# A change to a kernel

A Trainium2 kernel in raw Bass. Each change is traced through the code before it is run; then its result is given, and at the end why.

## The inputs

From the reference program:

~~~python
D_MODEL = 1024
BATCH = 1
SEQ = 256
DEPTH = 4
CHUNK = 64
N_MIXERS = 3
N_A = (DEPTH + 2) // 3
N_B = (DEPTH + 1) // 3
N_C = DEPTH // 3
D_FF = 2816
EPS = 1e-6
NEG_INF = -1e30
HEADS_A = 16
HEAD_DIM_A = D_MODEL // HEADS_A
LEFT_CHUNKS = 8
BAND = (LEFT_CHUNKS + 1) * CHUNK
REL_CLIP = 128
GMLP_CHUNK = 128
D_GATE = D_MODEL
GMLP_GROUPS = 8
GMLP_GROUP_DIM = D_GATE // GMLP_GROUPS
HEADS_C = 8
HEAD_DIM_C = D_MODEL // (2 * HEADS_C)
Q_BLOCK = 128
DEPTH_2 = 2
MEM_LEN = 256
NEG_INF_2 = -1e30
FORCE_SCORE = 1e4
CONV_CH = 512
CONV_WIDTH = 31
NSA_HEADS = 8
NSA_KV_GROUPS = 2
NSA_HEAD_DIM = 64
CMP_BLOCK = 32
CMP_STRIDE = 16
CMP_HIDDEN = 256
SLC_BLOCK = 64
N_SELECT = 16
WINDOW = 512
NSA_QBLOCK = 64
MLA_HEADS = 4
Q_RANK = 384
KV_RANK = 256
QK_NOPE = 128
QK_ROPE = 64
V_DIM = 128
ROPE_THETA = 10000.0
ATTN_QBLOCK = 128
REL_BUCKETS = 32
REL_MAX_DIST = 128
XATTN_HEADS = 4
XATTN_HEAD_DIM = 128
FFN_HIDDEN = -(-8 * D_MODEL // (3 * 256)) * 256
_drawn_inputs = setup_inputs
def setup_inputs(seed=0):
    out = dict(first_inputs(seed))
    for name, value in second_inputs(seed + 1).items():
        if name != "x":
            out[name + "_2"] = value
    return out
def setup_inputs(seed=0):
    import zlib
    import numpy as np
    out = dict(_drawn_inputs(seed))
    spreads = {}
    factors = {'b_ln_g': 3.661,
     'b_ln_b': 3.528,
     'rel_bias_2': 8.0,
     'norm_mix_2': 8.0,
     'norm_xattn_2': 8.0,
     'norm_mem_2': 8.0,
     'norm_ffn_2': 6.562,
     'norm_final_2': 2.704,
     'conv_b_2': 7.538,
     'conv_ln_g_2': 8.0,
     'conv_ln_b_2': 8.0,
     'cmp_pos_k_2': 8.0,
     'cmp_w1_k_2': 4.474,
     'cmp_b1_k_2': 8.0,
     'cmp_w2_k_2': 4.443,
     'cmp_b1_v_2': 8.0,
     'mla_norm_q_2': 8.0,
     'mla_norm_kv_2': 8.0}
    for name, (base, spread) in spreads.items():
        noise = np.random.default_rng([zlib.crc32(name.encode()), seed]).standard_normal(out[name].shape)
        drawn = base * np.exp(spread * noise) if base else spread * noise
        out[name] = jnp.asarray(drawn.astype(out[name].dtype))
    for name, factor in factors.items():
        out[name] = (out[name] * factor).astype(out[name].dtype)
    return out
~~~

## The kernel

This version passes the check below. Parts that the changes do not touch are left out, as marked.

~~~python
import math
from contextlib import ExitStack
import concourse.bass as bass
from concourse import mybir
F32 = mybir.dt.float32
F32R = mybir.dt.float32r
I32 = mybir.dt.int32
ALU = mybir.AluOpType
ACT = mybir.ActivationFunctionType
AX = mybir.AxisListType
P = 128
S = 256
NT = S // P
D = 1024
KD = D // P
DEPTH = 4
DEPTH2 = 2
D_FF = 2816
KF = D_FF // P
GROUPS_F = 1 + (D_FF - 256) // 512
# ... lines 21 to 25 left out
DH = 64
# ... lines 27 to 34 left out
CMP_STRIDE = 16
# ... lines 36 to 40 left out
NOPE = 128
ROPE = 64
# ... lines 43 to 51 left out
RING = 9
LOADS = 6
SLOT = 2048
# ... lines 55 to 57 left out
    def __init__(self, sem, reached, step=1):
        self.sem, self.reached, self.step, self.count = sem, reached, step, 0
    def next(self, key):
        self.count += self.step
        self.reached[key] = self.count
        return self.step
    def also(self, key):
        self.reached[key] = self.count
    def at(self, key):
        return self.reached.get(key, 1)
    def has(self, key):
        return key in self.reached
# ... lines 70 to 72 left out
    def take(self, pe, key):
        i = self.which[self.n % len(self.which)]
        self.n += 1
        if i in self.owner:
            for reader in self.readers:
                if reader.has(self.owner[i]):
                    pe.wait_ge(reader.sem, reader.at(self.owner[i]))
        self.owner[i] = key
        self.taken[key] = i
        return self.tiles[i]
    def of(self, key):
        return self.tiles[self.taken.get(key, 0)]
# ... lines 85 to 87 left out
        while bank in [self.which[(self.n + k) % len(self.which)] for k in range(n)]:
            self.n += 1
class Split:
    def __init__(self, high, low):
        self.high, self.low = high, low
    def __getitem__(self, i):
        return Split(self.high[i], self.low[i])
# ... lines 95 to 101 left out
def weight_chunks(w):
    out = []
    def cols(key, m, c0, n, each=256):
# ... lines 105 to 119 left out
        at = 0
# ... lines 121 to 130 left out
    for i in range(DEPTH):
        ffn(("ff1", i), w["ff1_w_in"][i], w["ff1_w_out"][i])
        kind, j = i % 3, i // 3
# ... lines 134 to 142 left out
    for l in range(DEPTH2):
# ... lines 144 to 156 left out
        for c in range(6):
            halves((*L, "merge", c), w_in, (COL_MERGE + c * 512, 512))
            if c in (1, 2):
                gate = [out.pop() for _ in range(2)][::-1]
# ... lines 161 to 181 left out
def build(nc, w, out, plan, stop=None):
# ... lines 183 to 188 left out
    for n, one in enumerate(whole):
# ... lines 190 to 198 left out
    with ExitStack() as ctx:
        def sb(name, shape, dt=F32):
            return ctx.enter_context(nc.sbuf_tensor("sb_" + name, shape, dt))
        def signal(name, step=1):
            return Signal(ctx.enter_context(nc.semaphore(name)), plan.setdefault(name, {}), step)
        fold = sb("fold", [P, 2, CMP_STRIDE])
        minus_half = sb("minus_half", [P, 16])
        mean_sq = sb("mean_sq", [P, 16])
        rstd = sb("rstd", [P, 16])
        lam = sb("lam", [P, 8])
        ssum = sb("ssum", [P, 8])
        with nc.sbuf_tensor("sb_parts", [P, RING, SLOT], F32R) as parts_of:
            ring_parts = parts_of
        ring = sb("ring", [P, RING, SLOT])
# ... lines 213 to 219 stand in the diff
        o_rows = sb("o_rows", [P, NT, D])
        ident = sb("ident", [P, P])
        gT = sb("gT", [P, 3, P])
        convwT = sb("convwT", [P, 2, P])
        subln = sb("subln", [P, P])
        cosb = sb("cosb", [P, NT, 32])
        sinb = sb("sinb", [P, NT, 32])
        tmp = sb("tmp", [P, 512])
        sc = sb("sc", [P, 3, 2 * S])
        prT = sb("prT", [P, 2, 2 * S])
# ... lines 230 to 235 stand in the diff
        row_factors = sc[:, 1, 0:S]
        diag = sc[:, 0, :].rearrange("p (n m) -> p n m", n=4)
        rtmp = o_rows[:, 0, :].rearrange("p (n m) -> p n m", n=4)
        line_dram = [nc.dram_tensor(f"line_dram{i}", [HEADS_A, 3 * P], F32).ap() for i in range(3)]
        with nc.sbuf_tensor("sb_hidden_high", [P, KF, S], F32R) as hid_high, \
                nc.sbuf_tensor("sb_hidden_low", [P, KF, S], F32R) as hid_low:
# ... lines 242 to 247 stand in the diff
        nmax = sb("nmax", [P, 3, 4])
        used = [0]
        def part(values, pattern=None, **dims):
# ... lines 251 to 254 left out
        used[0] = KF * S * 2
# ... lines 256 to 318 left out
        psum = [ctx.enter_context(nc.psum_tensor(f"bank{i}", [P, 512], F32)) for i in range(8)]
# ... lines 320 to 330 left out
        act_read = signal("act_read")
        dve_read = signal("dve_read")
        squared = signal("squared")
        high_ready = signal("high_ready")
        low_ready = signal("low_ready")
        dve_step = signal("dve_step")
        act_step = signal("act_step")
# ... lines 338 to 343 left out
        rstd_ready = signal("rstd_ready")
# ... lines 345 to 351 left out
        G, SB, TB, YB, SCORES, SUMMED = (Banks(psum, which, owner, taken, readers) for which in
# ... lines 353 to 356 left out
        chunk_end = plan.setdefault("chunk_end", {})
# ... lines 358 to 386 left out
        def gcol(key, k=0):
# ... lines 388 to 401 left out
        stages = []
# ... lines 403 to 415 left out
        def row_factor_of(st, t):
            return rstd[:, 2 + t:3 + t]
# ... lines 418 to 437 left out
        def halves(n, cols=slice(0, SLOT)):
# ... lines 439 to 490 left out
        def settle(eng, ins, sig, key=None):
            ins.then_inc(sig.sem, sig.next(key if key is not None else ("n", sig.count)))
            eng.wait_ge(sig.sem, sig.count)
# ... lines 494 to 584 left out
        def _(pe):
# ... lines 586 to 591 left out
            def mm(o, lhsT, rhs, start, stop):
                return nc.tensor.matmul(o, lhsT, rhs, start=start, stop=stop)
            def split_mm(o, lhsT, rhs, start, stop):
                for n, (a, b) in enumerate(three(lhsT, rhs)):
                    ins = mm(o, a, b, start and n == 0, stop and n == 2)
                return ins
# ... lines 598 to 695 left out
            def rows_gemm(ckeys, key, src, banks=None, before=None):
                if banks is None:
                    banks = [G.take(pe, (key, t)) for t in range(NT)]
# ... lines 699 to 715 left out
            def merged_output(st, ckeys, between):
                banks = []
# ... lines 718 to 737 left out
            def branch_gemm(st, name, n, src, take, between=None, n_high=None):
                L, key = ("l2", st[1]), (st, "y" + name)
                ckeys = [(*L, name, h) for h in range(2)]
                banks = [[take.take(pe, (key, t, h)) for h in range(2)] for t in range(NT)]
# ... lines 742 to 758 left out
            def tiled_output(st, turn_rest, take):
                ckeys = [(st, "out", c, h) for c in range(2) for h in range(2)]
                banks = []
# ... lines 762 to 783 left out
            def wide_gemm(st, ckeys, key, src, between=None, second=None):
                final = key[1] == "y"
                while awaited:
                    pe.wait_ge(dve_read.sem, dve_read.at(awaited.pop(0)))
                banks = [[((SB, TB)[t] if final else G).take(pe, (key, t, h)) for h in range(2)] for t in range(NT)]
                total = 2 * len(ckeys)
                def part_of(t, h, n, kk):
                    k = 2 * n + kk
                    return split_mm(banks[t][h][:, :], src[:, k, t * P:(t + 1) * P],
                                    view(ckeys[n])[:, kk, h * 512:(h + 1) * 512], k == 0, k == total - 1)
                def wait_for(n):
                    if st in ("ff1", "ff2", "ff3"):
                        pe.wait_ge(dve_read.sem, dve_read.at((key[0], "hid", (n + 1) // 2, (n + 1) % 2 if n else 0)))
                    arrived(ckeys[n])
                together = len(ckeys) - 2 if final else len(ckeys)
                for n in range(together):
                    if between and n == 4:
                        between()
                    if second and n == 1:
                        second()
                    wait_for(n)
                    for kk in range(2):
                        for t in range(NT):
                            for h in range(2):
                                ins = part_of(t, h, n, kk)
                    ins.then_inc(matmul_done.sem, matmul_done.next((key, "chunk", ckeys[n])))
                    chunk_end[ckeys[n]] = (key, "chunk", ckeys[n])
                if final:
                    for n in (together, together + 1):
                        wait_for(n)
                        chunk_end[ckeys[n]] = (key, 1, 1)
                    for t in range(NT):
                        for h in range(2):
                            for n in (together, together + 1):
                                for kk in range(2):
                                    if (t, h, n, kk) == (NT - 1, 1, together + 1, 1) and next_tile(key[0]):
                                        next_tile(key[0])()
                                    ins = part_of(t, h, n, kk)
# ... lines 822 to 847 stand in the diff
                for b in range(2 if g else 1):
                    bank = banks.take(pe, (st, "hid", g, b))
                    for c in range(2):
                        for t in range(NT):
                            ins = nc.tensor.transpose(bank[:, c * S + t * P:c * S + (t + 1) * P],
                                                      hid_f[:, t, (2 * b + c) * P:(2 * b + c + 1) * P], ident[:, :])
                    ins.then_inc(transposed.sem, transposed.next((st, "hid", g, b)))
            def attention(st, latent_inputs=None, tail=None, lead=None, lead_at=2):
                groups = groups_of(st)
                banks = {}
# ... lines 858 to 904 left out
            def turned_factors(st, n, c):
                pe.wait_ge(rstd_ready.sem, rstd_ready.at((n, 1)))
                bank = G.take(pe, (st, "factors"))
                for t in range(NT):
                    ins = nc.tensor.transpose(bank[:, t * P:(t + 1) * P], rstd[:, c + t:c + t + 1].broadcast_to([P, P]), ident[:, :])
                ins.then_inc(transposed.sem, transposed.next((st, "factors")))
# ... lines 911 to 947 left out
            def branches(st):
# ... lines 949 to 963 left out
                for c in range(6):
                    banks = None
                    if c in (1, 2):
# ... lines 967 to 969 left out
                        banks = [G.take(pe, ((st, "merge", c), t)) for t in range(NT)]
# ... lines 971 to 988 left out
                        ins.then_inc(matmul_done.sem, matmul_done.next((st, "hid", v)))
                    if c == 3:
                        pe.wait_ge(small_loaded.sem, small_loaded.at(st))
                        pe.wait_ge(act_read.sem, act_read.at((st, "hid", 1)))
# ... lines 993 to 1052 left out
            def memory(st):
                L = ("l2", st[1])
                turned_factors(st, (st, "mem"), 8)
                awaited.extend(((st, "mem"), b) for b in range(KD // 2))
# ... lines 1057 to 1061 left out
                awaited.extend(((st, "norm"), 1, b) for b in range(KD // 2))
# ... lines 1063 to 1074 left out
                for t in range(NT):
                    if t == 1:
                        turned_tile((st, "oT"), 1, o_rows, FOUR, range(2))
                    banks = [(TB, SB)[t].take(pe, ((st, "y"), t, h)) for h in range(2)]
# ... lines 1079 to 1090 left out
            def set_up():
# ... lines 1092 to 1099 left out
                pe.wait_ge(dve_step.sem, dve_step.at("onehot"))
# ... lines 1101 to 1107 left out
        def _(act):
            def copy(o, i, scale=1.0):
                return nc.scalar.activation(o, i, ACT.Copy, scale=scale)
# ... lines 1111 to 1118 left out
            def ahead(key, by=AHEAD):
                while split_to[0] <= min(chunk_index[key] + by, last_chunk):
                    n = split_to[0]
                    split_to[0] += 1
                    if whole[n]:
                        continue
                    act.wait_ge(slot_loaded[n % LOADS].sem, slot_loaded[n % LOADS].at(chunks[n][0]))
                    m = high_after[n]
                    if m is not None:
                        act.wait_ge(matmul_done.sem, matmul_done.at(chunk_end.get(chunks[m][0])))
                    nc.scalar.activation(halves(n, slice(0, filled(n))).high, ring[:, raw_in[n], 0:filled(n)], ACT.Copy) \
                        .then_inc(high_ready.sem, high_ready.next(n))
# ... lines 1131 to 1139 stand in the diff
                for b in range(nk // 2):
                    act.wait_ge(transposed.sem, transposed.at((n, t, b)))
                    for kt in (2 * b, 2 * b + 1):
                        ins = copy(dst.high[:, kt, t * P:(t + 1) * P], turned_norm(n, t, kt), gain(kt))
                    ins.then_inc(act_step.sem, act_step.next((n, t, b)))
            def x_squares(st, t):
                for h in range(2):
                    act.wait_ge(x_ready.sem, x_ready.at((st, t, h)))
                    squares(x[:, t, h * 512:(h + 1) * 512], 4 + 2 * t + h, (norm_after(st), t, h))
            def turn(st):
                follows = norm_after(st)
                plain = bool(follows) and follows != "final" and in_rows(follows[0])
                for t in range(NT):
                    if plain and t == 1 and st not in gain_for:
                        norm_high(follows[0], 0)
                    for h in range(2):
                        if plain and (t, h) == (1, 1) and st in gain_for:
                            norm_high(follows[0], 0)
# ... lines 1158 to 1164 stand in the diff
                        x_squares(st, t)
                if plain:
                    for t in range(NT):
# ... lines 1168 to 1170 left out
            def columns(n, gain, dst, nk=KD):
                for b in range((nk + 1) // 2):
                    act.wait_ge(transposed.sem, transposed.at((n, b)))
                    bank = G.of((n, b))
                    for kt in range(2 * b, min(2 * b + 2, nk)):
                        ins = copy(dst(kt).high, bank[:, (kt % 2) * S:(kt % 2 + 1) * S], gain(kt) if gain else 1.0)
                    ins.then_inc(act_step.sem, act_step.next((n, b)))
            def stage_before_ended(st):
                act.wait_ge(x_ready.sem, x_ready.at((stages[stages.index(st) - 1], NT - 1, 1)))
            def ffn(st):
                norm_high(st, 1)
                for t in range(NT):
                    ahead((st, "first", t))
                    act.wait_ge(matmul_done.sem, matmul_done.at((st, "up", 0, t)))
                    act.wait_ge(rstd_ready.sem, rstd_ready.at(((st, "norm"), t)))
# ... lines 1186 to 1206 stand in the diff
            def hidden_high(st, g):
                for b in range(2 if g else 1):
                    act.wait_ge(transposed.sem, transposed.at((st, "hid", g, b)))
                    k = 2 * (2 * g - 1 + b) if g else 0
                    copy(hidT.high[:, k:k + 2, :], G.of((st, "hid", g, b))[:, :].rearrange("p (c s) -> p c s", c=2)) \
                        .then_inc(act_step.sem, act_step.next((st, "hid", g, b)))
            def head_squares(st, t, b):
                act.wait_ge(dve_read.sem, dve_read.at((st, "o", t, b)))
                for m in range(2):
                    squares_free()
                    c = (2 * b + m) * P
                    ins = nc.scalar.activation(xn[:, 0, 512:640], o_rows[:, t, c:c + P], ACT.Square,
                                               accum_out=ssum[:, 2 * b + m:2 * b + m + 1])
                    ins.then_inc(squared.sem, squared.next((st, "subln", t, b)))
            def attention(st, lead=None):
                groups = groups_of(st)
                differential = st[0] == "mix" and st[1] % 3 == 2
                for i in range(len(groups) + 2):
# ... lines 1225 to 1240 left out
                    if i < len(groups):
# ... lines 1242 to 1244 left out
                        for j, u in enumerate(g["units"]):
# ... lines 1246 to 1248 left out
                            ins = nc.scalar.activation(part_of, part_of, ACT.Exp, scale=-1.0, bias=nmax[:, i % 3, j:j + 1],
                                                       accum_out=sums[:, u["t"], u["col"]:u["col"] + 1])
                            if g["apart"] or j == g["n"] - 1:
                                ins.then_inc(weighed.sem, weighed.next((st, i, j)))
            def mixer(st):
# ... lines 1254 to 1265 left out
                if i % 3 == 1:
# ... lines 1267 to 1272 left out
                    for c in (2, 3, 0, 1):
                        if c == 1:
                            spatial_columns()
                        for t in range(NT):
                            ahead((st, "in", c, t))
                            act.wait_ge(matmul_done.sem, matmul_done.at(((st, "in", c), t)))
                            if c == 2:
                                act.wait_ge(rstd_ready.sem, rstd_ready.at(((st, "norm"), t)))
                            dst = (u_rows if c < 2 else g_rows)[:, t, (c % 2) * 512:(c % 2) * 512 + 512]
# ... lines 1282 to 1285 left out
                else:
                    for c in range(2):
                        ahead((st, "in", 4 + c, 0))
                        act.wait_ge(matmul_done.sem, matmul_done.at(((st, "v", c), 0)))
                        act.wait_ge(rstd_ready.sem, rstd_ready.at(((st, "norm"), 0)))
# ... lines 1291 to 1307 left out
            def branches(st):
# ... lines 1309 to 1336 left out
                for t in range(NT):
                    act.wait_ge(dve_read.sem, dve_read.at(((st, "rest", 1), t)))
                    for n, (c0, c1) in enumerate(((R_CQ, R_CKV), (R_CKV, R_KPE))):
                        squares_free()
                        nc.scalar.activation(junk[:, 0:c1 - c0], rest[:, t, c0:c1], ACT.Square,
                                             accum_out=ssum[:, 2 * n + t:2 * n + t + 1]) \
# ... lines 1343 to 1374 left out
                        act.wait_ge(matmul_done.sem, matmul_done.at((st, "hid", v)))
# ... lines 1376 to 1378 left out
                        ins.then_inc(act_read.sem, act_read.next((st, "hid", v)))
                    if c == 4:
                        columns((st, "latT"), latent_gain(l), lambda k: oT[:, k, :], 5)
                nc.scalar.activation(lam[:, 7:8], lam[:, 6:7], ACT.Silu).then_inc(act_step.sem, act_step.next((st, "silu")))
# ... lines 1383 to 1485 left out
        def _(pool):
            def step(ins, key=None):
                settle(pool, ins, pool_step, key)
            def power(key, c0, n):
                pool.wait_ge(mean_ready.sem, mean_ready.at(key))
                pool.tensor_tensor(rstd[:, c0:c0 + n], mean_sq[:, c0:c0 + n], minus_half[:, 0:n], ALU.pow) \
                    .then_inc(rstd_ready.sem, rstd_ready.next(key))
# ... lines 1493 to 1508 left out
            for st in stages:
                follows = norm_after(st)
                plain = bool(follows) and follows != "final" and in_rows(follows[0])
                kind, i = st
# ... lines 1513 to 1517 left out
                if kind == "mix" and i % 3 == 2:
                    pool.wait_ge(rstd_ready.sem, rstd_ready.count)
                    pool.wait_ge(dve_read.sem, dve_read.at(((st, "norm"), 1, 3)))
# ... lines 1521 to 1527 left out
                if kind == "l2":
                    pool.wait_ge(rstd_ready.sem, rstd_ready.count)
                    pool.wait_ge(dve_read.sem, dve_read.at(((st, "norm"), 1, 3)))
# ... lines 1531 to 1538 left out
                    pool.wait_ge(dve_read.sem, dve_read.at(((st, "conv low"), 1)))
# ... lines 1540 to 1554 left out
        def _(dve):
# ... lines 1556 to 1559 left out
            def ahead(key, by=AHEAD):
                while split_to[0] <= min(chunk_index[key] + by, last_chunk):
                    n = split_to[0]
                    split_to[0] += 1
                    if whole[n]:
                        continue
                    dve.wait_ge(high_ready.sem, high_ready.at(n))
                    both = halves(n, slice(0, filled(n)))
                    V.tensor_tensor(both.low, ring[:, raw_in[n], 0:filled(n)], both.high.bitcast(F32), ALU.subtract) \
                        .then_inc(low_ready.sem, low_ready.next(n))
# ... lines 1570 to 1574 left out
            def mean_of_halves(n, t, c, s0, key, factor=1.0, between=None):
                f2 = factor ** 2
                dve.wait_ge(squared.sem, squared.at((n, t, 0)))
# ... lines 1578 to 1580 left out
                dve.wait_ge(squared.sem, squared.at((n, t, 1)))
                V.scalar_tensor_tensor(mean_sq[:, c:c + 1], ssum[:, s0 + 1:s0 + 2], 1.0 / (D * f2), mean_sq[:, c:c + 1],
                                       ALU.mult, ALU.add).then_inc(mean_ready.sem, mean_ready.next(key))
# ... lines 1584 to 1586 left out
            def row_factor(n, t):
                mean_of_halves(n, t, 2 + t, 4 + 2 * t, (n, t))
                dve.wait_ge(rstd_ready.sem, rstd_ready.at((n, t)))
                V.tensor_scalar(diag[:, t, :], ident[:, :], rstd[:, 2 + t:3 + t], None, ALU.mult) \
                    .then_inc(rows_ready.sem, rows_ready.next((n, t)))
            def turn(st, between=None):
                factor = 1.0 if st[0] == "mix" else 0.5
# ... lines 1594 to 1596 left out
                for t in range(NT):
                    if gkey:
                        n = gain_n[gkey]
                        dve.wait_ge(gain_loaded[n % 2].sem, gain_loaded[n % 2].at(gkey))
# ... lines 1601 to 1608 stand in the diff
                                norm_low(follows[0], 0)
                        mean_of_halves(st, t, t, 2 * t, (st, "post", t), factor, first_half)
                        times_gain(1)
                        if t == 1 and follows and follows != "final" and follows[0][0] != "xattn" and not plain:
                            norm_low(follows[0], 0)
                        dve.wait_ge(rstd_ready.sem, rstd_ready.at((st, "post", t)))
                    if plain and not gkey and t == 1:
                        norm_low(follows[0], 0)
                    for h in range(2):
                        half = slice(h * 512, (h + 1) * 512)
                        bank, key = output(st, t, h)
                        if gkey:
                            dve.wait_ge(dve_read.sem, dve_read.at(key))
                            V.scalar_tensor_tensor(x[:, t, half], xn[:, t, half], rstd[:, t:t + 1], x[:, t, half], ALU.mult, ALU.add) \
# ... lines 1623 to 1629 stand in the diff
                    if not gkey and t == 1 and follows and follows != "final" and follows[0][0] != "xattn" and not plain:
                        norm_low(follows[0], 0)
                    if gkey and t == NT - 1:
# ... lines 1633 to 1635 left out
                    if norm_after(st) == "final":
                        mean_of_halves("final", t, 2 + t, 4 + 2 * t, ("final", t))
                        dve.wait_ge(rstd_ready.sem, rstd_ready.at(("final", t)))
# ... lines 1639 to 1648 left out
            def columns(n, gain, dst, nk=KD):
                for b in range((nk + 1) // 2):
                    dve.wait_ge(act_step.sem, act_step.at((n, b)))
# ... lines 1652 to 1661 left out
                tile_low((st, "norm"), t, lambda kt: gcol(gain_before(st), kt), normed_into(st))
            def tile_low(n, t, gain, dst, nk=KD):
                for b in range(nk // 2):
                    dve.wait_ge(act_step.sem, act_step.at((n, t, b)))
                    for kt in (2 * b, 2 * b + 1):
                        d = dst[:, kt, t * P:(t + 1) * P]
                        if gain:
                            ins = V.scalar_tensor_tensor(d.low, turned_norm(n, t, kt), gain(kt), d.high.bitcast(F32),
                                                         ALU.mult, ALU.subtract)
                        else:
                            ins = V.tensor_tensor(d.low, turned_norm(n, t, kt), d.high.bitcast(F32), ALU.subtract)
                    ins.then_inc(dve_read.sem, dve_read.next((n, t, b)))
            def ffn(st):
                norm_low(st, 1)
                row_mean(st, 1)
# ... lines 1677 to 1704 stand in the diff
            def hidden_low(st, g):
                for b in range(2 if g else 1):
                    dve.wait_ge(act_step.sem, act_step.at((st, "hid", g, b)))
                    k = 2 * (2 * g - 1 + b) if g else 0
                    V.tensor_tensor(hidT.low[:, k:k + 2, :], G.of((st, "hid", g, b))[:, :].rearrange("p (c s) -> p c s", c=2),
                                    hidT.high[:, k:k + 2, :].bitcast(F32), ALU.subtract) \
                        .then_inc(dve_read.sem, dve_read.next((st, "hid", g, b)))
            def attention(st, evacuate, tail=None, lead=None, factors_read=None):
                groups = groups_of(st)
                for i in range(len(groups) + 4):
                    if lead and i == 2:
                        lead()
                    if i < len(groups):
# ... lines 1718 to 1724 left out
                        for j in range(g["n"]):
                            cols = slice(j * g["kn"], (j + 1) * g["kn"])
# ... lines 1727 to 1749 left out
            def even(st, n, c0, rows=o_rows):
                def f(acc, bank):
                    _, _, t, b = acc
                    cols = slice(c0 + b * n, c0 + (b + 1) * n)
# ... lines 1754 to 1759 left out
            def differential(st):
                factor = 1.0 - (0.8 - 0.6 * math.exp(-0.3 * st[1]))
                open_heads = []
                def mean_of_heads(t, b):
                    dve.wait_ge(squared.sem, squared.at((st, "subln", t, b)))
# ... lines 1765 to 1767 left out
                def normed(t, b):
                    dve.wait_ge(rstd_ready.sem, rstd_ready.at((st, "subln", t, b)))
# ... lines 1770 to 1796 left out
                def combine(t, b, n, first, second):
                    cols = inv[:, t, 4 * b:4 * b + 2 * n]
# ... lines 1799 to 1807 left out
            def sparse(st):
                def f(acc, bank):
                    _, _, t, br = acc
                    cols = inv[:, t, 8 * br:8 * br + 8]
# ... lines 1812 to 1814 left out
                    if br == 0:
                        dve.wait_ge(act_step.sem, act_step.at((st, "gates")))
# ... lines 1817 to 1821 left out
                    if br:
                        ins = V.tensor_tensor(o, o, tmp[:, :], ALU.add)
                        if br == 2:
                            settle(dve, ins, rows_ready, (st, "o", t))
# ... lines 1826 to 1828 left out
            def distances(c):
                if c == 1:
                    dve.wait_ge(pool_step.sem, pool_step.at("distances"))
                    step(V.scalar_tensor_tensor(relC, relC, -1.0, relC, ALU.mult, ALU.max))
# ... lines 1833 to 1841 stand in the diff
                if i % 3 == 1:
                    def spatial_columns():
                        for b in (1, 3):
# ... lines 1845 to 1859 left out
                    dve.wait_ge(rstd_ready.sem, rstd_ready.at((st, "ln")))
# ... lines 1861 to 1887 left out
                else:
                    row_mean(st, 1)
                    for c in range(2):
# ... lines 1891 to 1893 left out
                        dve.wait_ge(rstd_ready.sem, rstd_ready.at(((st, "norm"), 1)))
# ... lines 1895 to 1919 left out
            def merge(st, name, n, t, halves=range(2)):
# ... lines 1921 to 1923 left out
                for h in halves:
                    dve.wait_ge(matmul_done.sem, matmul_done.at((k, t, h)))
                    bank = G.of((k, t, h))
                    gate = gate_half[2 * n + h][:, t, :]
# ... lines 1928 to 2101 left out
            def memory(st):
# ... lines 2103 to 2123 left out
                dve.wait_ge(rstd_ready.sem, rstd_ready.at(((st, "norm"), 1)))
# ... lines 2125 to 2161 left out
            def set_up_rest():
# ... lines 2163 to 2177 left out
                dve.wait_ge(act_step.sem, act_step.at("lambda"))
# ... lines 2179 to 2191 left out
def kernel(**inputs):
    import numpy as np
    import concourse.bacc as bacc
# ... lines 2195 to 2201 stand in the diff
            arrays[f"in_{name}_dram"] = a
            args[name] = nc.dram_tensor(f"in_{name}_dram", a.shape, mybir.dt.from_np(a.dtype), kind="ExternalInput").ap()
        out = nc.dram_tensor("out_0_dram", (1, S, D), F32, kind="ExternalOutput").ap()
        build(nc, args, out, plan, STOP)
    return run_bass_kernel_spmd(nc, [arrays], core_ids=[0]).results[0]["out_0_dram"]
~~~

## The check

Each version is built for the chip and then run in the instruction-level simulator with its race detector on. The run must end, and the outputs must be finite and agree with the reference within bounds. A version can fail by a data race, a semaphore race, a deadlock, NaN or inf, wrong values, a read of memory that it has not written, or a refusal by the build. The simulator fills memory that was never written with NaN and refuses most reads of bytes that still belong to an earlier tile. The race detector takes semaphore waits and drains, with what follows from them, as order. Queue order serves between TensorE's matmuls and transposes, except in the row-tile case below; on another engine it does not order a compute instruction's write after an earlier compute instruction's read, whatever the distance. It also counts as data races, when nothing orders them, two engines on one PSUM bank and 32-partition quadrant, reads included; two matmuls from different row tiles of one tiling mode into one bank and quadrant; and two Pool instructions in which different Q7 cores both read or both write the same 16 partitions, the cores being counted from each operand's start partition. A wait on an engine's compute instruction covers its earlier compute instructions. Most reads of SBUF or PSUM bytes last written under another tensor's name are refused, padding included.

## Change 1, to the kernel above

~~~diff
--- before.py
+++ after.py
@@ -213,7 +213,8 @@
         x = sb("x", [P, NT, D])
         with nc.sbuf_tensor("sb_latent_kv", [P, 2, KD * S], F32) as latent_of:
             latent_kv = latent_of
-        hT = Split(sb("hT_high", [P, KD, S], F32R), sb("hT_low", [P, KD, S], F32R))
+        hT_both = sb("hT_both", [P, 2, KD, S], F32R)
+        hT = Split(hT_both[:, 0, :, :], hT_both[:, 1, :, :])
         oT = Split(sb("oT_high", [P, KD, S], F32R), sb("oT_low", [P, KD, S], F32R))
         xn = sb("xn", [P, NT, D])
         gain_row = [sb(f"gain_row{i}", [P, D]) for i in range(2)]
@@ -230,6 +231,7 @@
         sums = sb("sums", [P, NT, 32])
         inv = sb("inv", [P, NT, 32])
         silu = prT
+        silu_columns = prT[:, :, :].rearrange("p a (b s) -> p (a b) s", b=2)
         hid_f = sc
         tmp2 = xn[:, 1, 512:1024]
         junk = prT[:, 0, :]
@@ -242,6 +244,7 @@
             hidT = Split(hid_high, hid_low)
         AR = 13988
         arena = sb("arena", [P, AR])
+        halves_f = sb("halves_f", [P, 8, S])
         valid = sb("valid", [P, NT])
         stats = sb("stats", [P, 2, 6])
         moments = sb("moments", [P, NT, 2])
@@ -822,26 +825,34 @@
                             ins.then_inc(matmul_done.sem, matmul_done.next((key, t, h)))
             def ffn(st):
                 first_rows(st, [(st, "first", h) for h in range(2)], lambda t: (st, "up", 0, t))
+                turned_factors(st, (st, "norm"), 2)
+                for t in range(NT):
+                    for b in range(KD // 2):
+                        pe.wait_ge(dve_read.sem, dve_read.at(((st, "norm"), t, b)))
                 for g in range(1, GROUPS_F):
                     for kind in ("gate", "up"):
-                        banks = [G.take(pe, (st, kind, g, t)) for t in range(NT)]
+                        banks = [(YB if kind == "gate" else G).take(pe, (st, kind, g, j)) for j in range(4)]
                         for h in range(2):
                             ckey = (st, kind, g, h)
                             arrived(ckey)
                             s = view(ckey)
-                            for t in range(NT):
+                            for j in range(4):
+                                cols = slice(j * P, (j + 1) * P)
                                 for k in range(4):
-                                    ins = split_mm(banks[t][:, :], hT[:, 4 * h + k, t * P:(t + 1) * P], s[:, k, :],
-                                                   h == 0 and k == 0, h == 1 and k == 3)
+                                    kt = 4 * h + k
+                                    if kt:
+                                        mm(banks[j][:, 0:S], s.low[:, k, cols], hT.high[:, kt, :], False, False)
+                                    ins = mm(banks[j][:, :], s.high[:, k, cols], hT_both[:, :, kt, :], kt == 0, kt == KD - 1)
+                                    if kt == 0:
+                                        ins = mm(banks[j][:, 0:S], s.low[:, k, cols], hT.high[:, kt, :], False, False)
                                 if h == 1:
-                                    ins.then_inc(matmul_done.sem, matmul_done.next((st, kind, g, t)))
+                                    ins.then_inc(matmul_done.sem, matmul_done.next((st, kind, g, j)))
                             if h == 0:
                                 ins.then_inc(matmul_done.sem, matmul_done.next((st, kind, g, "half")))
-                            chunk_end[ckey] = (st, kind, g, 1 if h else "half")
-                            if kind == "gate" and h == 0:
-                                turned_hidden(st, g - 1, YB)
-                wide_gemm(st[0], [(st, "out", m) for m in range(KF // 2)], (st, "y"), hidT, set_up if st == stages[0] else None,
-                          lambda: turned_hidden(st, GROUPS_F - 1, G))
+                            chunk_end[ckey] = (st, kind, g, 3 if h else "half")
+                            if g == 1 and kind == "gate" and h == 0:
+                                turned_hidden(st, 0, G)
+                wide_gemm(st[0], [(st, "out", m) for m in range(KF // 2)], (st, "y"), hidT, set_up if st == stages[0] else None)
             def turned_hidden(st, g, banks):
                 for t in range(NT):
                     pe.wait_ge(dve_read.sem, dve_read.at((st, "up", g, t)))
@@ -1131,9 +1142,9 @@
             def squares_free():
                 if squared.count:
                     act.wait_ge(squared.sem, squared.count)
-            def squares(src, c, key):
+            def squares(src, c, key, factor=1.0):
                 squares_free()
-                nc.scalar.activation(junk, src, ACT.Square, accum_out=ssum[:, c:c + 1]).then_inc(squared.sem, squared.next(key))
+                nc.scalar.activation(junk, src, ACT.Square, scale=factor, accum_out=ssum[:, c:c + 1]).then_inc(squared.sem, squared.next(key))
             def norm_high(st, t):
                 tile_high((st, "norm"), t, lambda kt: gcol(gain_before(st), kt), normed_into(st))
             def tile_high(n, t, gain, dst, nk=KD):
@@ -1158,7 +1169,7 @@
                         if st in gain_for:
                             bank, done = output(st, t, h)
                             act.wait_ge(matmul_done.sem, matmul_done.at(done))
-                            squares(bank[:, :], 2 * t + h, (st, t, h))
+                            squares(bank[:, :], 2 * t + h, (st, t, h), 1.0 if st[0] == "mix" else row_factor_of(st, t))
                     if t == 1 and follows and follows != "final" and follows[0][0] != "xattn" and not plain:
                         norm_high(follows[0], 0)
                     if follows and not plain:
@@ -1186,21 +1197,61 @@
                     squares_free()
                     nc.scalar.activation(silu[:, t, 0:S], G.of((st, "up", 0, t))[:, 0:S], ACT.Silu, scale=row_factor_of(st, t)) \
                         .then_inc(act_read.sem, act_read.next((st, "up", 0, t)))
+                def low_half(kind, g, j):
+                    act.wait_ge(matmul_done.sem, matmul_done.at((st, kind, g, j)))
+                    last_read = (kind, g, j - 2) if j > 1 else ("gate", g, j + 2) if kind == "up" else ("up", g - 1, j + 2)
+                    if last_read[1]:
+                        act.wait_ge(dve_read.sem, dve_read.at((st, *last_read)))
+                    copy(halves_f[:, j % 2, :], G.of((st, kind, g, j))[:, S:2 * S]).then_inc(act_read.sem, act_read.next((st, kind, g, j)))
+                def silu_of(g, j):
+                    act.wait_ge(dve_step.sem, dve_step.at((st, "summed gate", g, j)))
+                    if g == 1:
+                        act.wait_ge(dve_read.sem, dve_read.at((st, "up", 0, 1)))
+                    else:
+                        act.wait_ge(dve_step.sem, dve_step.at((st, "hidden", g - 1, j)))
+                    nc.scalar.activation(silu_columns[:, j, :], halves_f[:, 2 + j % 2, :], ACT.Silu) \
+                        .then_inc(act_step.sem, act_step.next((st, "silu", g, j)))
+                def high_of(g, j):
+                    act.wait_ge(dve_step.sem, dve_step.at((st, "hidden", g, j)))
+                    copy(hidT.high[:, 4 * g - 2 + j, :], halves_f[:, 4 + j % 2, :]) \
+                        .then_inc(act_step.sem, act_step.next((st, "hid high", g, j)))
                 for g in range(1, GROUPS_F):
                     ahead((st, "gate", g, 0))
-                    hidden_high(st, g - 1)
+                    if g == 1:
+                        hidden_high(st, 0)
+                    else:
+                        low_half("up", g - 1, 0)
+                        low_half("up", g - 1, 1)
+                        high_of(g - 1, 0)
                     ahead((st, "gate", g, 1))
-                    for t in range(NT):
-                        act.wait_ge(matmul_done.sem, matmul_done.at((st, "gate", g, t)))
-                        act.wait_ge(dve_read.sem, dve_read.at((st, "up", g - 1, t)))
-                        nc.scalar.activation(silu[:, t, :], G.of((st, "gate", g, t))[:, :], ACT.Silu, scale=row_factor_of(st, t)) \
-                            .then_inc(act_read.sem, act_read.next((st, "gate", g, t)))
-                    for h in range(2):
-                        ahead((st, "up", g, h))
+                    if g > 1:
+                        low_half("up", g - 1, 2)
+                        high_of(g - 1, 1)
+                        low_half("up", g - 1, 3)
+                        high_of(g - 1, 2)
+                        high_of(g - 1, 3)
+                    ahead((st, "up", g, 0))
+                    low_half("gate", g, 0)
+                    low_half("gate", g, 1)
+                    silu_of(g, 0)
+                    low_half("gate", g, 2)
+                    silu_of(g, 1)
+                    ahead((st, "up", g, 1))
+                    low_half("gate", g, 3)
+                    silu_of(g, 2)
+                    silu_of(g, 3)
                 for m in range(KF // 2 - 1):
                     ahead((st, "out", m))
                     if m == 0:
-                        hidden_high(st, GROUPS_F - 1)
+                        low_half("up", GROUPS_F - 1, 0)
+                        low_half("up", GROUPS_F - 1, 1)
+                        high_of(GROUPS_F - 1, 0)
+                    if m == 1:
+                        low_half("up", GROUPS_F - 1, 2)
+                        high_of(GROUPS_F - 1, 1)
+                        low_half("up", GROUPS_F - 1, 3)
+                        high_of(GROUPS_F - 1, 2)
+                        high_of(GROUPS_F - 1, 3)
                     if m == 4 and st == stages[0]:
                         set_up()
                 turn(st)
@@ -1601,8 +1652,12 @@
                         def times_gain(h):
                             half = slice(h * 512, (h + 1) * 512)
                             bank, key = output(st, t, h)
-                            V.tensor_tensor(xn[:, t, half], bank[:, :], gain_row[n % 2][:, half], ALU.mult) \
-                                .then_inc(dve_read.sem, dve_read.next(key))
+                            if st[0] == "mix":
+                                ins = V.tensor_tensor(xn[:, t, half], bank[:, :], gain_row[n % 2][:, half], ALU.mult)
+                            else:
+                                ins = V.scalar_tensor_tensor(xn[:, t, half], bank[:, :], row_factor_of(st, t), gain_row[n % 2][:, half],
+                                                             ALU.mult, ALU.mult)
+                            ins.then_inc(dve_read.sem, dve_read.next(key))
                         def first_half():
                             times_gain(0)
                             if plain and t == 1:
@@ -1623,7 +1678,11 @@
                                 .then_inc(x_ready.sem, x_ready.next((st, t, h)))
                         else:
                             dve.wait_ge(matmul_done.sem, matmul_done.at(key))
-                            settle(dve, V.tensor_tensor(x[:, t, half], x[:, t, half], bank[:, :], ALU.add), dve_read, key)
+                            if st[0] == "ff3":
+                                ins = V.scalar_tensor_tensor(x[:, t, half], bank[:, :], row_factor_of(st, t), x[:, t, half], ALU.mult, ALU.add)
+                            else:
+                                ins = V.tensor_tensor(x[:, t, half], x[:, t, half], bank[:, :], ALU.add)
+                            settle(dve, ins, dve_read, key)
                             tick(x_ready, (st, t, h))
                     if between and t == 0:
                         between()
@@ -1677,28 +1736,59 @@
                 for t in range(NT):
                     ahead((st, "first", t))
                     dve.wait_ge(act_read.sem, act_read.at((st, "up", 0, t)))
-                    dve.wait_ge(rstd_ready.sem, rstd_ready.at(((st, "norm"), t)))
-                    V.scalar_tensor_tensor(hid_f[:, t, 0:S], G.of((st, "up", 0, t))[:, S:2 * S], row_factor_of(st, t),
-                                           silu[:, t, 0:S], ALU.mult, ALU.mult) \
+                    V.tensor_tensor(hid_f[:, t, 0:S], G.of((st, "up", 0, t))[:, S:2 * S], silu[:, t, 0:S], ALU.mult) \
                         .then_inc(dve_read.sem, dve_read.next((st, "up", 0, t)))
+                factors_in(st, halves_f[:, 6, :])
+                def gate_sum(g, j):
+                    dve.wait_ge(act_read.sem, act_read.at((st, "gate", g, j)))
+                    if (g, j) > (1, 1):
+                        dve.wait_ge(act_step.sem, act_step.at((st, "silu", *((g, j - 2) if j > 1 else (g - 1, j + 2)))))
+                    one = halves_f[:, 2 + j % 2, :]
+                    settle(dve, V.tensor_tensor(one, G.of((st, "gate", g, j))[:, 0:S], halves_f[:, j % 2, :], ALU.add),
+                           dve_read, (st, "gate", g, j))
+                    V.tensor_tensor(one, one, halves_f[:, 6, :], ALU.mult).then_inc(dve_step.sem, dve_step.next((st, "summed gate", g, j)))
+                def up_sum(g, j):
+                    dve.wait_ge(act_read.sem, act_read.at((st, "up", g, j)))
+                    one = halves_f[:, 4 + j % 2, :]
+                    settle(dve, V.tensor_tensor(one, G.of((st, "up", g, j))[:, 0:S], halves_f[:, j % 2, :], ALU.add),
+                           dve_read, (st, "up", g, j))
+                    dve.wait_ge(act_step.sem, act_step.at((st, "silu", g, j)))
+                    V.tensor_tensor(one, one, silu_columns[:, j, :], ALU.mult).then_inc(dve_step.sem, dve_step.next((st, "hidden", g, j)))
+                def low_of(g, j):
+                    dve.wait_ge(act_step.sem, act_step.at((st, "hid high", g, j)))
+                    d = hidT[:, 4 * g - 2 + j, :]
+                    ins = V.tensor_tensor(d.low, halves_f[:, 4 + j % 2, :], d.high.bitcast(F32), ALU.subtract)
+                    settle(dve, ins, dve_read, (st, "hid", g, j // 2) if j % 2 else (st, "hid part", g, j))
+                def first_sums(g):
+                    up_sum(g, 0)
+                    up_sum(g, 1)
+                    low_of(g, 0)
+                def last_sums(g):
+                    up_sum(g, 2)
+                    low_of(g, 1)
+                    up_sum(g, 3)
+                    low_of(g, 2)
+                    low_of(g, 3)
                 for g in range(1, GROUPS_F):
                     ahead((st, "gate", g, 0))
-                    hidden_low(st, g - 1)
+                    if g == 1:
+                        hidden_low(st, 0)
+                    else:
+                        first_sums(g - 1)
                     ahead((st, "gate", g, 1))
-                    for h in range(2):
-                        ahead((st, "up", g, h))
-                    for t in range(NT):
-                        dve.wait_ge(act_read.sem, act_read.at((st, "gate", g, t)))
-                        dve.wait_ge(matmul_done.sem, matmul_done.at((st, "up", g, t)))
-                        V.scalar_tensor_tensor(hid_f[:, t, :], G.of((st, "up", g, t))[:, :], row_factor_of(st, t), silu[:, t, :],
-                                               ALU.mult, ALU.mult) \
-                            .then_inc(dve_read.sem, dve_read.next((st, "up", g, t)))
+                    if g > 1:
+                        last_sums(g - 1)
+                    ahead((st, "up", g, 0))
+                    for j in range(3):
+                        gate_sum(g, j)
+                    ahead((st, "up", g, 1))
+                    gate_sum(g, 3)
                     if st == stages[0] and g in (1, 2):
                         (set_up_lines if g == 1 else set_up_angles)()
                 for m in range(KF // 2 - 1):
                     ahead((st, "out", m))
-                    if m == 0:
-                        hidden_low(st, GROUPS_F - 1)
+                    if m < 2:
+                        (first_sums, last_sums)[m](GROUPS_F - 1)
                     if m == 4 and st == stages[0]:
                         set_up_rest()
                 turn(st)
@@ -1833,9 +1923,9 @@
                 else:
                     for h in range(4 * (c - 2), 4 * (c - 1)):
                         step(V.tensor_scalar(relC[:, h, :], relC[:, h, :], -(DH ** 0.5) * 2.0 ** (-8.0 * (h + 1) / HEADS_C), None, ALU.mult))
-            def factors_in(st):
+            def factors_in(st, dst=row_factors):
                 dve.wait_ge(transposed.sem, transposed.at((st, "factors")))
-                settle(dve, V.tensor_copy(row_factors, G.of((st, "factors"))[:, 0:S]), dve_read, (st, "factors"))
+                settle(dve, V.tensor_copy(dst, G.of((st, "factors"))[:, 0:S]), dve_read, (st, "factors"))
             def mixer(st):
                 i = st[1]
                 norm_low(st, 1)
@@ -2195,7 +2285,7 @@
     from concourse.bass_utils import run_bass_kernel_spmd
     plan = {}
     for _ in range(3):
-        nc = bacc.Bacc("TRN2", target_bir_lowering=False, num_devices=1)
+        nc = bacc.Bacc("TRN2", target_bir_lowering=False, num_devices=1, dynamic_dma_scratch_size=128)
         arrays, args = {}, {}
         for name in _INS:
             a = np.ascontiguousarray(inputs[name])
~~~

### Trace

1. The hunks, in order.
- a. `hT` becomes two views of one tensor `hT_both` [P,2,KD,S] F32R.
- b. `silu_columns`: `prT` seen as [P,4,S].
- c. New `halves_f` [P,8,S] F32, 8192 bytes per partition.
- d. PE `ffn`: adds `turned_factors`, waits on `dve_read` norm keys, four banks per kind (YB for gate, G for up), weights as lhsT, `turned_hidden` only for g=0, no `second` in `wide_gemm`.
- e. ACT `squares` gains `scale=factor`; non-mix stages pass `row_factor_of`.
- f. ACT `ffn`: `low_half`, `silu_of`, `high_of`; `halves_f` slots 0 to 5.
- g. DVE `times_gain` and the ff3 residual multiply by `row_factor_of`.
- h. DVE `ffn`: `factors_in` into slot 6, `gate_sum`, `up_sum`, `low_of`.
- i. `factors_in` takes `dst`; scratch size set to 128.

2. Space. Growth is 8192 bytes. The DMA scratch, 16 KiB by the Trainium skill, "SBUF — State Buffer", is set to 128. The total is not formed here.

3. Shapes. GROUPS_F = 1 + 2560//512 = 6, so g runs 1 to 5. Hidden chunk 4g−2+j is 2..5 at g=1, 10..13 at g=3 and 18..21 at g=5; with 0..1 from g=0 this fills KF=22. The moving operand `hT_both[:, :, kt, :]` is [P,2,256], 512 columns, one bank. Its step of 2048 elements stays inside the row of 4096.

4. PSUM bits. At kt=0 the 512-wide matmul has start set and writes the whole bank, then low·high adds into 0:S. For kt>0 both add, also across h=1. Columns 0:S hold high·high + low·high and S:2S hold high·low, summed later by `gate_sum` and `up_sum`. The three terms are all there.

5. Row factor r. Gate: multiplied by slot 6, whose column s carries r of token s from the transposed broadcast. Up: no factor, and g=0 drops it too. The output y therefore lacks r per row. It is restored in `squares`, `times_gain` and the ff3 residual. Is `rstd[:, 2+t]` still the old value then? DVE reads it for tile t in `times_gain(1)` before the `x` update of tile t, and the next norm follows `x_ready`. ACT reads it before `x_squares(st, t)` on its own queue, behind `squares_free`. The rewrite comes after both reads. The definition of `gain_for` is left out.

6. Bank reuse. `take` waits on every reader that holds the owner key. The key (st, kind, g, j) is in `act_read` (`low_half`) and `dve_read` (the sums). The DVE read waits on `act_read` of the same key, so the two engines are not on one bank together. The bank lists of YB and G are left out.

7. Slots 0 and 1. ACT write order: gate(g,0..3), up(g,0..3), gate(g+1,0). `last_read` for up(g,0) is gate(g,2), for gate(2,0) it is up(1,2), for j>1 it is j−2. Each is the previous reader of slot j%2, keyed in `dve_read`. For gate(1,0) the wait is skipped; the previous stage ended long before.

8. Slots 2 and 3. `gate_sum` waits `act_step` "silu" of the previous user when (g,j) > (1,1), covering (1,2), (1,3), (2,0). The add is settled before the multiply, and `silu_of` waits "summed gate". Ordered.

9. `silu_columns`. Slot 0 is `prT[:,0,0:S]`, slot 2 is `prT[:,1,0:S]`, both read by the g=0 product. `silu_of(1, j)` waits `dve_read` (st,"up",0,1), which covers t=0 too. For g>1 it waits "hidden" (g−1, j), the last reader of slot j.

10. Slots 4 and 5 against ACT. `up_sum(g,2)` overwrites slot 4, read by `high_of(g,0)`. `low_of(g,0)` came earlier on DVE, waited "hid high" (g,0), and was settled. For `up_sum(g,3)`, `low_of(g,1)` does the same. For `up_sum(g+1,0)`, `low_of(g,2)` and `low_of(g,3)` precede it. These close.

11. Slots 4 and 5 on DVE itself. In `up_sum` the add is settled, then the multiply increments `dve_step` "hidden". `low_of(g,j)` reads slot 4+j%2 after waiting "hid high", and ACT waited "hidden" before that copy. The read follows the multiply through ACT.

12. Slot 6. `factors_in` settles; `gate_sum` reads later. The next stage's write follows settled DVE instructions and waits.

13. `hidT` overwrite and read. `wait_for(n)` waits key ("hid", (n+1)//2, (n+1)%2): n=1 gives (1,0), n=2 gives (1,1), n=9 gives (5,0), n=10 gives (5,1). `low_of` records (g, j//2) at odd j: j=1 covers chunks 4g−2 and 4g−1, which n=2g−1 reads as k=2n, 2n+1. For g=5 that is 18, 19 at n=9. The keys match.

14. Cycles through PE banks. At g=1 after gate h=0, `turned_hidden(st, 0, G)` takes a G bank while four YB banks are open; the printed code shows no overlap. up(1) takes four G banks, waiting for readers of "up 0", "factors" and "hid 0", all emitted before gate(1,1) on ACT and DVE. Gate(g) waits readers of gate(g−1), emitted before `ahead((st,"gate",g,0))`. Up(g) waits readers of up(g−1,0..3), finished before `ahead((st,"up",g,0))`. No loop appears.

15. Cycles through the ring. ACT `ahead` waits for the end of the chunk that held the slot. `low_half("up", g−1, 0)` sits after `ahead(gate g,0)`, which needs only chunks RING slots back. `low_half("gate", g, 0)` follows `ahead(up g,0)`; the chunks awaited there depend on AHEAD and `high_after`, both left out. The old code ran `ahead(gate g,1)` before the gate read, one chunk less far.

16. Tail. `wide_gemm` takes SB and TB banks at its start. If these overlap G, the wait is on `up(5, j)` readers, which ACT emits at m=0 and m=1 after `ahead((st,"out",m))`. Which chunks those splits wait on depends on AHEAD and `high_after`, both left out. `wait_for(9)` comes long after m=1.

17. `junk` is `prT[:,0,:]`, slots 0 and 1 of `silu_columns`. The `squares` in `turn` wait the final matmul, which waited ("hid",5,1), after every `up_sum`. In the other direction the g=0 Silu follows `squares_free`, and `silu_of` follows DVE steps that waited on that Silu. `hT` is rewritten in `turn` after the output matmul, which completes after the earlier ones, as the Trainium skill, "TensorE: Matmul & The Clock Gate", states for matmuls.

18. Names. `latent_kv` is freed and overlays `hT`, now under the name `hT_both`; hT is written by ACT and DVE under that name before PE reads it, behind the norm waits. The readers of `latent_kv` are left out.

19. Weighing. No printed line yields a certain fault. The riskiest new access is the overwrite of `halves_f` slot 4 by `up_sum(g,2)`, closed by `dve.wait_ge(act_step.sem, act_step.at((st, "hid high", g, j)))` in `low_of`. Remaining doubt lies in space, the scratch setting and ring depth. The version is expected to pass.

Verdict before the run: it passes the check (chance of passing: 62 in 100).

### Result

The version passed the check. It also gave the right result on a Trainium2 chip.

## Why change 1 passed

A near version read memory that it had not written, or went out of bounds:

~~~text
RuntimeError: Attempt to read data for sbuf tensor sb_hT_both (id: 16) accessed memory that's potentially conflicting with
  - sb_hT_high (line 201, 
~~~

From that version to this one:

~~~diff
--- before.py
+++ after.py
@@ -214,7 +214,6 @@
         with nc.sbuf_tensor("sb_latent_kv", [P, 2, KD * S], F32) as latent_of:
             latent_kv = latent_of
-        with nc.sbuf_tensor("sb_hT_both", [P, 2, KD * S], F32R) as both_of:
-            hT_both = both_of
-        hT = Split(sb("hT_high", [P, KD, S], F32R), sb("hT_low", [P, KD, S], F32R))
+        hT_both = sb("hT_both", [P, 2, KD, S], F32R)
+        hT = Split(hT_both[:, 0, :, :], hT_both[:, 1, :, :])
         oT = Split(sb("oT_high", [P, KD, S], F32R), sb("oT_low", [P, KD, S], F32R))
         xn = sb("xn", [P, NT, D])
@@ -844,5 +843,5 @@
                                     if kt:
                                         mm(banks[j][:, 0:S], s.low[:, k, cols], hT.high[:, kt, :], False, False)
-                                    ins = mm(banks[j][:, :], s.high[:, k, cols], hT_both[:, :, kt * S:(kt + 1) * S], kt == 0, kt == KD - 1)
+                                    ins = mm(banks[j][:, :], s.high[:, k, cols], hT_both[:, :, kt, :], kt == 0, kt == KD - 1)
                                     if kt == 0:
                                         ins = mm(banks[j][:, 0:S], s.low[:, k, cols], hT.high[:, kt, :], False, False)
~~~

The change feeds one 512-wide matmul with the high and low halves of `hT` together, so its moving operand spans both halves. That read is where it could most easily have broken. The rule comes from the check's text: most reads of bytes last written under another tensor's name are refused.

The near version allocated `sb_hT_both` in a `with` block that closed at once, then placed `hT_high` and `hT_low` as separate tensors over the freed bytes. `tile_high` and `tile_low` wrote them under those names, likely through `normed_into`, whose body is left out. The matmul read `hT_both[:, :, kt * S:(kt + 1) * S]`. The message names that pair: a read of `sb_hT_both` conflicting with `sb_hT_high`.

The passing version keeps one live tensor, `hT_both = sb("hT_both", [P, 2, KD, S], F32R)`, and makes the halves views of it: `hT = Split(hT_both[:, 0, :, :], hT_both[:, 1, :, :])`. Writer and reader now share one name. The size is unchanged at 2·8·256·4 = 16384 bytes per partition. The added waits on `dve_read` for `((st, "norm"), t, b)` put the writes before the read. The near version on a chip: not run.

The trace in hindsight. Step 18 decided it: `hT` is written under the name `hT_both` before PE reads it. Step 19 ranked slot 4 of `halves_f` as riskiest instead.

The pairs in step 13 recount as stated. The step leaves out n=0, where `wait_for` waits on key ("hid",0,0) from `hidden_low`.

Steps 5, 6, 14, 15, 16 and 18 rested on left-out lines. The pass settles space, the scratch size, bank overlap and ring depth; the chip run confirms the values.

To carry over. When a change reads two separately named SBUF tensors through one wider operand, check that the writers use views of the same live tensor that the reader names, not tensors placed over a freed overlay.
